# A change to a kernel

A Trainium2 kernel in Tile. Each change is traced through the code before it is run; then its result is given, and at the end why.

## The inputs

From the reference program:

~~~python
D_MODEL = 2048
BATCH = 1
SEQ = 512
DEPTH = 1
D_MIX = D_MODEL
GLA_WIDTH = D_MIX // 2
MLSTM_WIDTH = D_MIX - GLA_WIDTH
GLA_HEADS = 4
MLSTM_HEADS = 4
GLA_DV = GLA_WIDTH // GLA_HEADS
GLA_DK = GLA_DV // 2
MLSTM_DV = MLSTM_WIDTH // MLSTM_HEADS
MLSTM_DQK = MLSTM_DV // 2
GLA_QK = GLA_HEADS * GLA_DK
MLSTM_QK = MLSTM_HEADS * MLSTM_DQK
GLA_LOWRANK = 16
GLA_TAU = 16.0
CONV_WIDTH = 4
CHUNK = 64
D_FF = 4 * D_MODEL
ALPHA = (2.0 * DEPTH) ** 0.25
BETA = (8.0 * DEPTH) ** -0.25
LN_EPS = 1e-5
N_MOD = 6
SPLITS = (GLA_QK, GLA_QK, GLA_WIDTH, GLA_WIDTH, GLA_LOWRANK,
          MLSTM_QK, MLSTM_QK, MLSTM_WIDTH, MLSTM_WIDTH, MLSTM_HEADS, MLSTM_HEADS)
D_IN = sum(SPLITS)
kernel_name = "hybrid_gla_mlstm_deepnorm_adaln"
_first_inputs = setup_inputs
_narrow_inputs = setup_inputs
~~~

The reference program's inputs, by name, type and shape:

~~~text
x: float32 [1, 512, 2048]
c: float32 [1, 2048]
w_ada: float32 [1, 2048, 12288]
b_ada: float32 [1, 12288]
w_in: float32 [1, 2048, 6168]
gla_w_alpha_up: float32 [1, 16, 512]
gla_b_alpha: float32 [1, 512]
gla_norm_g: float32 [1, 1024]
mlstm_conv_w: float32 [1, 4, 1024]
mlstm_conv_b: float32 [1, 1024]
mlstm_b_i: float32 [1, 4]
mlstm_b_f: float32 [1, 4]
mlstm_norm_g: float32 [1, 1024]
w_out: float32 [1, 2048, 2048]
ln1_g: float32 [1, 2048]
ln1_b: float32 [1, 2048]
w_ff1: float32 [1, 2048, 8192]
w_ff2: float32 [1, 8192, 2048]
ln2_g: float32 [1, 2048]
ln2_b: float32 [1, 2048]
~~~

## The kernel

This version passes the check below. Lines that stand in the diff are not repeated here, as marked.

~~~python
import numpy as np
from contextlib import ExitStack
import concourse.bass as bass
import concourse.tile as tile
from concourse import mybir
from concourse.masks import make_identity
from concourse._compat import with_exitstack
F32 = mybir.dt.float32
F32R = mybir.dt.float32r
I32 = mybir.dt.int32
AF = mybir.ActivationFunctionType
ALU = mybir.AluOpType
PSUM = bass.MemoryType.PSUM
P = 128
S = 512
NT = S // P
D = 2048
KT = D // P
DFF = 4 * D
NH = 4
DV = 256
CB = 512
# ... lines 23 to 28 stand in the diff
GQ, GK, GV, GR, GA = 0, 512, 1024, 2048, 3072
MQ, MK, MV, MO, MI = 3088, 3600, 4112, 5136, 6160
SH1, SC1, G1, SH2, SC2, G2 = range(6)
@with_exitstack
def trunk_layer_kernel(
    ctx: ExitStack, tc: tile.TileContext,
    x, c, w_ada, b_ada, w_in, w_alpha, b_alpha, gla_g, conv_w, conv_b,
    b_i, b_f, ml_g, w_out, ln1_g, ln1_b, w_ff1, w_ff2, ln2_g, ln2_b, out,
):
    nc = tc.nc
    V, A, T, G = nc.vector, nc.scalar, nc.tensor, nc.gpsimd
    const = ctx.enter_context(tc.tile_pool(name="const", bufs=1))
    uy = ctx.enter_context(tc.tile_pool(name="uy", bufs=KT))
    strm = ctx.enter_context(tc.tile_pool(name="strm", bufs=3))
    ps = ctx.enter_context(tc.tile_pool(name="ps", bufs=6, space=PSUM))
    pa = ctx.enter_context(tc.tile_pool(name="pa", bufs=2, space=PSUM))
    def mm_bank(name):
        return ps.tile([P, CB], F32, tag="mm", name=name)
    def aux_bank(name):
        return pa.tile([P, CB], F32, tag="aux", name=name)
    ident = const.tile([P, P], F32, name="ident")
    make_identity(nc, ident)
    ones = const.tile([P, P], F32, name="ones")
    G.memset(ones, 1.0)
    neghalf = const.tile([P, 16], F32, name="neghalf")
    G.memset(neghalf, -0.5)
    rows_c = const.tile([KT, P], F32, name="rows_c")
    nc.sync.dma_start(rows_c, c.rearrange("o (j p) -> (o j) p", p=P))
    ctp = aux_bank("ctp")
    T.transpose(ctp[:, :KT], rows_c, ident[:KT, :KT])
    cs = const.tile([P, KT], F32, name="cs")
    A.activation(cs, ctp[:, :KT], AF.Silu)
    def load_cols(name, parts):
        n = sum(r for _, r in parts)
        rt = strm.tile([n, P], F32, tag="raw", bufs=4, name=name + "_r")
        at = 0
        for ap, r in parts:
            nc.scalar.dma_start(rt[at:at + r, :], ap)
            at += r
        tp = aux_bank(name + "_p")
        T.transpose(tp[:, :n], rt, ident[:n, :n])
        ct = const.tile([P, n], F32, name=name + "_c")
        V.tensor_copy(ct, tp[:, :n])
        return ct
    def rows(ap):
        return ap.rearrange("o (j p) -> (o j) p", p=P)
    cA = load_cols("cA", [(rows(b_ada), 96), (rows(b_alpha), 4), (rows(gla_g), 8)])
    cB = load_cols("cB", [(rows(conv_w[0:1]), 8), (rows(conv_w[1:2]), 8),
                          (rows(conv_w[2:3]), 8), (rows(conv_w[3:4]), 8),
                          (rows(conv_b), 8), (rows(ml_g), 8),
                          (rows(ln1_g), KT), (rows(ln1_b), KT)])
    bal_c, glg_c = cA[:, 96:100], cA[:, 100:108]
# ... lines 81 to 137 stand in the diff
        T.matmul(bank, lhsT=wlo[:, t, sl], rhs=uh, start=False, stop=k == last)
    def mm_N(bank, whi, wlo, t, tt, k, act, last):
        uh, ul = act[0][k], act[1][k]
        sl = slice(tt * P, (tt + 1) * P)
# ... lines 142 to 166 stand in the diff
    def tt2k(name, shape=(P, S)):
        return mix.tile(list(shape), F32, tag="t", bufs=TB, name=name)
    gq, gk = [], []
    first = [(GQ, 512), (GK, 256)]
# ... lines 171 to 199 stand in the diff
            G.memset(o[:, 0:pad], 0.0)
        if scale is None:
            A.copy(o[:, pad:pad + S], bank)
        else:
# ... lines 204 to 260 stand in the diff
    G.affine_select(out=maskbig, in_=maskbig, pattern=[[1, P]], compare_op=ALU.is_ge,
                    fill=1e30, base=0, channel_multiplier=-1)
    keep = const.tile([P, P], I32, name="keep")
    keepf = tt2k("keepf", (P, P))
    G.affine_select(out=keepf, in_=ones, pattern=[[1, P]], compare_op=ALU.is_ge,
                    fill=0.0, base=0, channel_multiplier=-1)
    V.tensor_copy(keep, keepf)
    sTb = []
    for i in range(2):
        z = const.tile([P, P], F32, name=f"sT{i}")
        G.memset(z, 0.0)
        sTb.append(z)
    def log_sigmoid(z, name, shape=(P, S)):
        e = tt2k(name + "e", shape)
        A.activation(e, z, AF.Abs)
        A.activation(e, e, AF.Exp, scale=-1.0)
        A.activation(e, e, AF.Ln, bias=1.0)
        o = tt2k(name + "o", shape)
        V.scalar_tensor_tensor(o, z, 0.0, e, ALU.min, ALU.subtract)
        return o
    gss = mix.tile([P, NH, NT], F32, name="gss")
    grs = mix.tile([P, NH, NT], F32, name="grs")
    def gla_head(h):
        zb = aux_bank(f"z{h}")
        T.matmul(zb, lhsT=wal[:, h * P:(h + 1) * P], rhs=gaT, start=True, stop=True)
        z = tt2k(f"gz{h}")
        V.tensor_scalar(z, zb, bal_c[:, h:h + 1], None, ALU.add)
        la = log_sigmoid(z, f"gl{h}")
        V.tensor_scalar(la, la, 1.0 / TAU, None, ALU.mult)
        c64, c128 = tt2k(f"c64_{h}"), tt2k(f"c128_{h}")
        for n in range(8):
            sl = slice(n * 64, n * 64 + 64)
            V.tensor_tensor_scan(c64[:, sl], ones[:, :64], la[:, sl], 0.0, ALU.mult, ALU.add)
        for n in range(NT):
# ... lines 295 to 300 stand in the diff
        A.activation(k2, c64, AF.Exp, scale=-1.0)
        dec = mix.tile([P, NT], F32, tag="dec", bufs=2, name=f"dec{h}")
        A.activation(dec, c128[:, P - 1::P], AF.Exp)
        for n in range(NT):
            A.activation(k3[:, n, :], c64[:, n * P:n * P + 64], AF.Exp, scale=-1.0,
                         bias=c64[:, n * P + 63:n * P + 64])
        V.tensor_tensor(q1, q1, q, ALU.mult)
        V.tensor_tensor(k2, k2, k, ALU.mult)
        V.tensor_tensor(k3, k3, k.rearrange("p (n c) -> p n c", c=P)[:, :, 0:64], ALU.mult)
        e5 = tt2k(f"e5_{h}")
        for n in range(NT):
            sl = slice(n * P, n * P + P)
            A.activation(e5[:, sl], c128[:, sl], AF.Exp, scale=-1.0,
                         bias=c128[:, n * P + P - 1:n * P + P])
        A.activation(c128, c128, AF.Exp)
        q4, k5 = c128, e5
        V.tensor_tensor(k5, e5, k, ALU.mult)
        V.tensor_tensor(q4, c128, q, ALU.mult)
        st = mix.tile([P, 258], F32, tag="st", bufs=4, name=f"gS{h}")
        for n in range(NT):
            sl = slice(n * P, n * P + P)
            sp = aux_bank(f"gs{h}_{n}")
            T.matmul(sp[:, :P], lhsT=k2[:, sl], rhs=q1[:, sl], start=True, stop=True)
            T.matmul(sp[:64, 64:P], lhsT=k3[:, n, :], rhs=q1[:, n * P + 64:n * P + P],
                     start=True, stop=True)
            sT = sTb[(h * NT + n) % 2]
            V.copy_predicated(sT, keep, sp[:, :P])
            v = gv[n][:, h, :DV]
            ob = aux_bank(f"go{h}_{n}")
            T.matmul(ob[:, :DV], lhsT=sT, rhs=v, start=True, stop=n == 0)
            if n:
                T.matmul(ob[:, :DV], lhsT=q4[:, sl], rhs=st[:, :DV], start=False, stop=True)
            yo = y[n][:, h * DV:(h + 1) * DV]
            A.copy(yo, ob[:, :DV])
            A.activation(ob[:, :DV], yo, AF.Square, accum_out=gss[:, h, n:n + 1])
            if n < NT - 1:
                kp = aux_bank(f"gkT{h}_{n}")
                T.transpose(kp[:, :P], k5[:, sl], ident)
                kn = mix.tile([P, P], F32, tag="kn", bufs=2, name=f"gkn{h}_{n}")
                V.tensor_copy(kn, kp[:, :P])
                sb = aux_bank(f"gd{h}_{n}")
                T.matmul(sb[:, :DV], lhsT=kn, rhs=v, start=True, stop=True)
                if n == 0:
                    V.tensor_copy(st[:, :DV], sb[:, :DV])
                else:
                    V.scalar_tensor_tensor(st[:, :DV], st[:, :DV], dec[:, n:n + 1], sb[:, :DV],
                                           ALU.mult, ALU.add)
        V.tensor_scalar(gss[:, h], gss[:, h], 1.0 / DV, EPS, ALU.mult, ALU.add)
# ... lines 349 to 356 stand in the diff
    gc = tt2k("gc", (NH, S))
    for n in range(NT):
        sl = slice(n * P, n * P + P)
        V.tensor_tensor_scan(gc[:, sl], ones[:NH], lf[:, sl], 0.0, ALU.mult, ALU.add)
    V.tensor_tensor(mi, mi, gc, ALU.subtract)
    mrow = mix.tile([NH, S], F32, tag="row", bufs=3, name="mrow")
    wrow = mix.tile([NH, S], F32, tag="row", bufs=3, name="wrow")
    mprev = mix.tile([NH, NT], F32, name="mprev")
    V.memset(mprev[:, 0:1], 0.0)
    for n in range(NT):
        sl = slice(n * P, n * P + P)
        e = n * P + P - 1
        V.tensor_tensor_scan(mrow[:, sl], mi[:, sl], mi[:, sl], mprev[:, n:n + 1],
                             ALU.max, ALU.max)
        if n < NT - 1:
            V.tensor_tensor(mprev[:, n + 1:n + 2], gc[:, e:e + 1], mrow[:, e:e + 1], ALU.add)
        A.activation(wrow[:, sl], mrow[:, sl], AF.Exp, scale=-1.0, bias=mprev[:, n:n + 1])
    V.tensor_tensor(gc, gc, mrow, ALU.add)
    A.activation(gc, gc, AF.Exp, scale=-1.0)
    acol = mix.tile([P, NT, NH], F32, name="acol")
    ecol = mix.tile([P, NT, NH], F32, name="ecol")
    for src, dst, nm in ((mi, acol, "a"), (gc, ecol, "e")):
        tp = aux_bank("tp" + nm)
        for n in range(NT):
            T.transpose(tp[:, n * NH:(n + 1) * NH], src[:, n * P:n * P + P], ident[:NH, :NH])
        V.tensor_copy(dst, tp[:, :NT * NH].rearrange("p (n h) -> p n h", h=NH))
    sel = mix.tile([NH, NH, P], F32, tag="row", bufs=3, name="sel")
    for h in range(NH):
        G.affine_select(out=sel[:, h, :], in_=ones[:NH], pattern=[[0, P]],
# ... lines 386 to 392 stand in the diff
            o = tt2k(f"cv{i}")
            V.tensor_scalar(o, xp[:, 0:S], cvw_c[:, i:i + 1], cvb_c[:, i:i + 1],
                            ALU.mult, ALU.add)
            for j in range(1, 4):
                V.scalar_tensor_tensor(o, xp[:, j:j + S], cvw_c[:, j * 8 + i:j * 8 + i + 1], o,
                                       ALU.mult, ALU.add)
# ... lines 399 to 405 stand in the diff
        mbc = tt2k(f"mbc{h}")
        A.copy(mbc, mb)
        wb = aux_bank(f"wb{h}")
        T.matmul(wb, lhsT=sel[:, h, :], rhs=wrow, start=True, stop=True)
        q, k = mqk[h], mqk[NH + h][:, :S]
        wl = mix.tile([P, NT], F32, tag="wl", bufs=2, name=f"wl{h}")
        V.tensor_copy(wl, wb[:, P - 1::P])
        qw = tt2k(f"qw{h}")
        V.scalar_tensor_tensor(qw, q[:, :S], QSCALE, wb, ALU.mult, ALU.mult)
        wk = mix.tile([P, NT], F32, tag="wk", bufs=2, name=f"wk{h}")
        V.tensor_tensor(wk, acol[:, :, h], mbc[:, P - 1::P], ALU.subtract)
        A.activation(wk, wk, AF.Exp)
        wt = tt2k(f"wt{h}")
        for n in range(NT):
            sl = slice(n * P, n * P + P)
            V.scalar_tensor_tensor(wt[:, sl], mbc[:, sl], acol[:, n, h:h + 1], maskbig,
                                   ALU.subtract, ALU.max)
        A.activation(wt, wt, AF.Exp, scale=-1.0)
        st = mix.tile([P, 258], F32, tag="st", bufs=4, name=f"mC{h}")
        hst = mix.tile([P, NT, 6], F32, tag="hst", bufs=2, name=f"hst{h}")
        hmv = mix.tile([P, NT, 2], F32, tag="hmv", bufs=2, name=f"hmv{h}")
        for n in range(NT):
            sl = slice(n * P, n * P + P)
            sp = aux_bank(f"ms{h}_{n}")
            T.matmul(sp[:, :P], lhsT=k[:, sl], rhs=q[:, sl], start=True, stop=True)
            sT = mix.tile([P, P], F32, tag="msT", bufs=2, name=f"msT{h}_{n}")
            V.scalar_tensor_tensor(sT, sp[:, :P], QSCALE, wt[:, sl], ALU.mult, ALU.mult)
            v = mv[n][:, h, 0:DV + 1]
            ob = aux_bank(f"mo{h}_{n}")
            T.matmul(ob[:, :DV + 1], lhsT=sT, rhs=v, start=True, stop=n == 0)
            if n:
                T.matmul(ob[:, :DV + 1], lhsT=qw[:, sl], rhs=st[:, :DV + 1],
                         start=False, stop=True)
            dd = mix.tile([P, 1], F32, tag="dd", bufs=2, name=f"dd{h}_{n}")
            V.tensor_scalar(dd, ob[:, DV:DV + 1], -1.0, ecol[:, n, h:h + 1],
                            ALU.mult, ALU.max)
            V.tensor_tensor(dd, dd, ob[:, DV:DV + 1], ALU.max)
            V.reciprocal(dd, dd)
            yo = y[n][:, 1024 + h * DV:1024 + (h + 1) * DV]
            V.tensor_scalar(yo, ob[:, :DV], dd, None, ALU.mult)
            V.bn_stats(hst[:, n, :], yo)
            V.bn_aggr(hmv[:, n, :], hst[:, n, :])
            if n < NT - 1:
                kp = aux_bank(f"mkT{h}_{n}")
                T.transpose(kp[:, :P], k[:, sl], ident)
                kn = mix.tile([P, P], F32, tag="kn", bufs=2, name=f"mkn{h}_{n}")
                V.tensor_scalar(kn, kp[:, :P], wk[:, n:n + 1], None, ALU.mult)
                sb = aux_bank(f"md{h}_{n}")
                T.matmul(sb[:, :DV + 1], lhsT=kn, rhs=v, start=True, stop=True)
                if n == 0:
                    V.tensor_copy(st[:, :DV + 1], sb[:, :DV + 1])
                else:
                    V.scalar_tensor_tensor(st[:, :DV + 1], st[:, :DV + 1], wl[:, n:n + 1],
                                           sb[:, :DV + 1], ALU.mult, ALU.add)
        hr = mix.tile([P, NT], F32, tag="hr", bufs=2, name=f"hr{h}")
        V.tensor_scalar(hr, hmv[:, :, 1], EPS, None, ALU.add)
        G.tensor_tensor(hr, hr, neghalf[:, :NT], ALU.pow)
        for n in range(NT):
            yo = y[n][:, 1024 + h * DV:1024 + (h + 1) * DV]
            V.tensor_scalar(yo, yo, hmv[:, n, 0:1], hr[:, n:n + 1], ALU.subtract, ALU.mult)
# ... lines 466 to 472 stand in the diff
            for i in range(2):
                h = 2 * g + i
# ... lines 475 to 491 stand in the diff
        gcol = glg_c[:, k:k + 1] if k < 8 else mlg_c[:, k - 8:k - 7]
# ... lines 493 to 498 stand in the diff
    def bcast_row(col0, name):
        o = ff.tile([P, D], F32, tag="gbc", name=name)
        for b in range(NCB):
            bk = aux_bank(f"{name}{b}")
            for i in range(4):
                k = 4 * b + i
                dg = ff.tile([P, P], F32, tag="dg", bufs=2, name=f"{name}d{k}")
                V.tensor_scalar(dg, ident, mod[:, col0 + k:col0 + k + 1], None, ALU.mult)
                T.matmul(bk[:, i * P:(i + 1) * P], lhsT=ones, rhs=dg, start=True, stop=True)
            A.copy(o[:, b * CB:(b + 1) * CB], bk)
        return o
    def layer_stats(st, name):
        mv_ = ff.tile([P, 2], F32, tag="lmv", bufs=4, name=name + "mv")
        V.bn_aggr(mv_, st)
        rs = ff.tile([P, 1], F32, tag="lrs", bufs=4, name=name + "rs")
        V.tensor_scalar(rs, mv_[:, 1:2], EPS, None, ALU.add)
        G.tensor_tensor(rs, rs, neghalf[:, :1], ALU.pow)
        return mv_[:, 0:1], rs
    g1b = bcast_row(G1 * KT, "g1b")
    z = [ff.tile([P, D], F32, tag="z", bufs=NT, name=f"z{t}") for t in range(NT)]
# ... lines 519 to 553 stand in the diff
        gb = ln_rows(ln1_g, ln1_b, b, f"ln1r{b}")
# ... lines 555 to 612 stand in the diff
_DROP = ("x", "w_ada", "w_in", "gla_w_alpha_up", "mlstm_conv_w", "w_out", "w_ff1", "w_ff2")
def kernel(**inputs):
    import concourse.bacc as bacc
    from concourse.bass_utils import run_bass_kernel_spmd
    nc = bacc.Bacc("TRN2", target_bir_lowering=False, num_devices=1)
    arrays, args = {}, []
    for name in _INS:
        a = np.ascontiguousarray(inputs[name])
        if name in _DROP:
            a = a.reshape(a.shape[1:])
        arrays[f"in_{name}_dram"] = a
        args.append(nc.dram_tensor(f"in_{name}_dram", a.shape, mybir.dt.from_np(a.dtype),
                                   kind="ExternalInput").ap())
    args.append(nc.dram_tensor("out_0_dram", (S, D), F32, kind="ExternalOutput").ap())
    with tile.TileContext(nc) as tc:
        trunk_layer_kernel(tc, *args)
    r = run_bass_kernel_spmd(nc, [arrays], core_ids=[0])
    return r.results[0]["out_0_dram"].reshape(1, S, D)
~~~

## The check

Each version is built for the chip and then run in the instruction-level simulator with its race detector on. The run must end, and the outputs must be finite and agree with the reference within bounds. A version can fail by a data race, a semaphore race, a deadlock, NaN or inf, wrong values, a read of memory that it has not written, or a refusal by the build. The simulator fills memory that was never written with NaN and refuses most reads of bytes that still belong to an earlier tile. Tile gives a tile its slot at its first write; tiles of one tag take their slots in the order in which the code first writes them, while other ready work may be reordered; a deadlock over slots is found when the kernel is built.

## Change 1, to the kernel above

~~~diff
--- before.py
+++ after.py
@@ -23,6 +23,7 @@
 NCB = D // CB
 ALPHA = 2.0 ** 0.25
 EPS = 1e-5
+HC = 8
 TB = 7
 TAU = 16.0
 QSCALE = 128.0 ** -0.5
@@ -81,57 +82,79 @@
     cvw_c, cvb_c, mlg_c = cB[:, 0:32], cB[:, 32:40], cB[:, 40:48]
     l1g_c, l1b_c = cB[:, 48:64], cB[:, 64:80]
     mod = const.tile([P, 96], F32, name="mod")
-    def split(hi, lo, src):
+    def split(hi, lo, src, eng=None):
         A.copy(hi, src)
-        V.tensor_tensor(lo, src, hi, ALU.subtract)
+        (eng or V).tensor_tensor(lo, src, hi, ALU.subtract)
     def raw_unit(src, r0, c0, n, name):
         raw = strm.tile([P, 2, CB], F32, tag="raw", bufs=4, name=name)
         nc.sync.dma_start(raw[:, :, :n],
                           src[r0:r0 + 2 * P, c0:c0 + n].rearrange("(t p) c -> p t c", p=P))
         return raw
-    def w_unit(src, r0, c0, n, name):
+    def w_unit(src, r0, c0, n, name, eng=None):
         raw = raw_unit(src, r0, c0, n, name + "r")
         hi = strm.tile([P, 2, CB], F32R, tag="hi", name=name + "h")
         lo = strm.tile([P, 2, CB], F32R, tag="lo", name=name + "l")
-        split(hi[:, :, :n], lo[:, :, :n], raw[:, :, :n])
+        split(hi[:, :, :n], lo[:, :, :n], raw[:, :, :n], eng)
         return hi, lo
-    def ada_block(v, b):
-        acc = strm.tile([P, CB], F32, tag="aacc", bufs=2, name=f"aacc{v}_{b}")
+    def matvec(src, c0, scal, name):
+        acc = strm.tile([P, CB], F32, tag="aacc", bufs=2, name=name)
         for kp in range(KT // 2):
-            raw = raw_unit(w_ada, kp * 2 * P, v * D + b * CB, CB, f"wa{v}_{b}_{kp}")
+            raw = raw_unit(src, kp * 2 * P, c0, CB, f"{name}_{kp}")
             for t in range(2):
                 k = 2 * kp + t
                 if k == 0:
-                    V.tensor_scalar(acc, raw[:, t, :], cs[:, 0:1], None, ALU.mult)
+                    V.tensor_scalar(acc, raw[:, t, :], scal(0), None, ALU.mult)
                 else:
-                    V.scalar_tensor_tensor(acc, raw[:, t, :], cs[:, k:k + 1], acc,
-                                           ALU.mult, ALU.add)
+                    V.scalar_tensor_tensor(acc, raw[:, t, :], scal(k), acc, ALU.mult, ALU.add)
             yield
-        mp = aux_bank(f"mp{v}_{b}")
+        return acc
+    def to_cols(acc, name):
+        mp = aux_bank(name)
         for i in range(4):
             T.matmul(mp[:, i:i + 1], lhsT=acc[:, i * P:(i + 1) * P], rhs=ones[:, 0:1],
                      start=True, stop=True)
+        return mp[:, :4]
+    def ada_block(v, b):
+        acc = yield from matvec(w_ada, v * D + b * CB, lambda k: cs[:, k:k + 1], f"wa{v}_{b}")
         o = v * KT + b * 4
-        V.tensor_tensor(mod[:, o:o + 4], mp[:, :4], cA[:, o:o + 4], ALU.add)
+        V.tensor_tensor(mod[:, o:o + 4], to_cols(acc, f"mp{v}_{b}"), cA[:, o:o + 4], ALU.add)
         if v in (SC1, SC2):
             V.tensor_scalar(mod[:, o:o + 4], mod[:, o:o + 4], 1.0, None, ALU.add)
         yield
     def modc(v, k):
         return mod[:, v * KT + k:v * KT + k + 1]
+    bqk = const.tile([P, 8], F32, name="bqk")
+    gv_bias = []
     def background():
-        for v in (SC2, SH2, G1):
+        for i, c0 in enumerate((GQ, GK)):
+            acc = yield from matvec(w_in, c0, lambda k: modc(SH1, k), f"bqk{i}")
+            V.tensor_copy(bqk[:, 4 * i:4 * i + 4], to_cols(acc, f"bqkp{i}"))
+        acc = yield from matvec(w_in, GV, lambda k: modc(SH1, k), "bgv")
+        bb = aux_bank("bgvp")
+        T.matmul(bb, lhsT=ones, rhs=acc, start=True, stop=True)
+        for tt in range(NT):
+            o = gv[tt][:, 0:2, 0:DV]
+            V.tensor_tensor(o, o, bb.rearrange("p (h d) -> p h d", d=DV), ALU.add)
+        gv_bias.append(True)
+        yield
+        for v in (G1, SC2, SH2, G2):
             for b in range(NCB):
                 yield from ada_block(v, b)
     bg = background()
-    def bg_step():
-        next(bg, None)
+    def bg_step(n=1):
+        for _ in range(n):
+            next(bg, None)
+    def bg1(kp):
+        bg_step()
+    def bg2(kp):
+        bg_step(3)
     u_hi, u_lo = [None] * KT, [None] * KT
     def uy_tiles(k, name):
         h = uy.tile([P, S], F32R, tag="h", name=f"{name}h{k}")
         l = uy.tile([P, S], F32R, tag="l", name=f"{name}l{k}")
         return h, l
-    def mm_T(bank, whi, wlo, t, j, k, act, last):
-        uh, ul = act[0][k], act[1][k]
+    def mm_T(bank, whi, wlo, t, j, k, act, last, tk=slice(0, S)):
+        uh, ul = act[0][k][:, tk], act[1][k][:, tk]
         sl = slice(j * P, (j + 1) * P)
         T.matmul(bank, lhsT=whi[:, t, sl], rhs=uh, start=k == 0, stop=False)
         T.matmul(bank, lhsT=whi[:, t, sl], rhs=ul, start=False, stop=False)
@@ -142,25 +165,25 @@
         T.matmul(bank, lhsT=uh[:, sl], rhs=whi[:, t, :], start=k == 0, stop=False)
         T.matmul(bank, lhsT=uh[:, sl], rhs=wlo[:, t, :], start=False, stop=False)
         T.matmul(bank, lhsT=ul[:, sl], rhs=whi[:, t, :], start=False, stop=k == last)
-    def group_T(src, c0, name, act, step=None, n=CB):
-        banks = [mm_bank(f"{name}b{j}") for j in range(n // P)]
+    def group_T(src, c0, name, act, step=None, n=CB, banks=None, tk=slice(0, S)):
+        banks = banks or [mm_bank(f"{name}b{j}") for j in range(n // P)]
         for kp in range(KT // 2):
             hi, lo = w_unit(src, kp * 2 * P, c0, n, f"{name}w{kp}")
             for j in range(n // P):
                 for t in range(2):
-                    mm_T(banks[j], hi, lo, t, j, 2 * kp + t, act, KT - 1)
+                    mm_T(banks[j][:, tk], hi, lo, t, j, 2 * kp + t, act, KT - 1, tk)
             if step:
-                step()
+                step(kp)
         return banks
-    def group_N(src, r0, c0, nk, name, act, step=None):
-        banks = [mm_bank(f"{name}b{j}") for j in range(NT)]
+    def group_N(src, r0, c0, nk, name, act, step=None, tts=range(NT)):
+        banks = {tt: mm_bank(f"{name}b{tt}") for tt in tts}
         for kp in range(nk // 2):
             hi, lo = w_unit(src, r0 + kp * 2 * P, c0, CB, f"{name}w{kp}")
-            for tt in range(NT):
+            for tt in tts:
                 for t in range(2):
                     mm_N(banks[tt], hi, lo, t, tt, 2 * kp + t, act, nk - 1)
             if step:
-                step()
+                step(kp)
         return banks
     ypool = tc.alloc_tile_pool(name="ypool", bufs=NT)
     mix = tc.alloc_tile_pool(name="mix", bufs=1)
@@ -171,29 +194,43 @@
     fbanks = [mm_bank(f"f{j}") for j in range(6)]
     act_u = (u_hi, u_lo)
     xr = x.rearrange("(t p) d -> p t d", p=P)
+    xbs = []
+    def u_tile(k, name, shift):
+        xb = xbs[k // 4]
+        i = k % 4
+        tp = aux_bank(f"{name}p{k}")
+        for t in range(NT):
+            T.transpose(tp[:, t * P:(t + 1) * P], xb[:, t, i * P:(i + 1) * P], ident)
+        uf = tt2k(f"{name}f{k}")
+        if shift:
+            A.activation(uf, tp, AF.Identity, bias=modc(SH1, k), scale=modc(SC1, k))
+        else:
+            A.activation(uf, tp, AF.Copy, scale=modc(SC1, k))
+        u_hi[k], u_lo[k] = uy_tiles(k, name)
+        split(u_hi[k], u_lo[k], uf)
     for b in range(NCB):
         xb = ypool.tile([P, NT, CB], F32, tag="y", name=f"xb{b}")
         nc.sync.dma_start(xb, xr[:, :, b * CB:(b + 1) * CB])
-        for v in (SC1, SH1):
-            for _ in ada_block(v, b):
-                pass
+        xbs.append(xb)
+        for _ in ada_block(SC1, b):
+            pass
         for i in range(4):
-            k = 4 * b + i
-            tp = aux_bank(f"xT{k}")
-            for t in range(NT):
-                T.transpose(tp[:, t * P:(t + 1) * P], xb[:, t, i * P:(i + 1) * P], ident)
-            uf = tt2k(f"uf{k}")
-            V.tensor_scalar(uf, tp, modc(SC1, k), modc(SH1, k), ALU.mult, ALU.add)
-            u_hi[k], u_lo[k] = uy_tiles(k, "u")
-            split(u_hi[k], u_lo[k], uf)
+            u_tile(4 * b + i, "xs", False)
         for kp in (2 * b, 2 * b + 1):
             jb = 0
             for c0, n in first:
-                hi, lo = w_unit(w_in, kp * 2 * P, c0, n, f"f{c0}_{kp}")
+                hi, lo = w_unit(w_in, kp * 2 * P, c0, n, f"f{c0}_{kp}", G)
                 for j in range(n // P):
                     for t in range(2):
                         mm_T(fbanks[jb + j], hi, lo, t, j, 2 * kp + t, act_u, KT - 1)
                 jb += n // P
+    def shifts():
+        for b in range(NCB):
+            yield from ada_block(SH1, b)
+    sh = shifts()
+    def sh_step(kp):
+        for _ in range(3):
+            next(sh, None)
     def evac_qk(bank, name, scale=None, pad=0):
         o = mix.tile([P, 516], F32, tag="qk", bufs=8, name=name)
         if pad:
@@ -204,57 +241,56 @@
             A.activation(o[:, pad:pad + S], bank, AF.Copy, scale=scale)
         return o
     for h in range(NH):
-        gq.append(evac_qk(fbanks[h], f"gq{h}", QSCALE))
+        gq.append(evac_qk(fbanks[h], f"gq{h}"))
     for h in range(2):
         gk.append(evac_qk(fbanks[4 + h], f"gk{h}"))
-    for j, bk in enumerate(group_T(w_in, GK + 256, "gk", act_u, bg_step, 256)):
+    for j, bk in enumerate(group_T(w_in, GK + 256, "gk", act_u, sh_step, 256)):
         gk.append(evac_qk(bk, f"gk{2 + j}"))
-    def narrow(t):
-        return t.rearrange("p a b -> p (a b)")[:, :KT * 24].rearrange("p (k c) -> p k c", c=24)
-    wg = narrow(strm.tile([P, 2, CB], F32, tag="raw", bufs=4, name="wg"))
-    wg_hi = narrow(strm.tile([P, 2, CB], F32R, tag="hi", name="wg_hi"))
-    wg_lo = narrow(strm.tile([P, 2, CB], F32R, tag="lo", name="wg_lo"))
+    def v_tiles(name):
+        vt = [mix.tile([P, NH, 258], F32, tag="v", bufs=NT, name=f"{name}{t}") for t in range(NT)]
+        for t in vt:
+            G.memset(t[:, :, 256:258], 1.0)
+        return vt
+    def proj_v(c0, name, vt, gs, step):
+        for g in gs:
+            banks = group_N(w_in, 0, c0 + g * CB, KT, f"{name}{g}", act_u, step)
+            for tt in range(NT):
+                A.copy(vt[tt][:, 2 * g:2 * g + 2, 0:DV],
+                       banks[tt].rearrange("p (h d) -> p h d", d=DV))
+    gv = v_tiles("gv")
+    proj_v(GV, "gv", gv, (0,), sh_step)
+    for _ in sh:
+        pass
+    for k in range(KT):
+        u_tile(k, "u", True)
+    wg = strm.tile([P, 2, CB], F32, tag="raw", bufs=4, name="wg")
+    wgr = wg.rearrange("p a b -> p (a b)")[:, :KT * 24].rearrange("p (k c) -> p k c", c=24)
     with nc.allow_non_contiguous_dma(reason="narrow gate columns"):
-        nc.scalar.dma_start(wg[:, :, 0:16], w_in[:, GA:GA + 16].rearrange("(k p) c -> p k c", p=P))
-        nc.scalar.dma_start(wg[:, :, 16:24], w_in[:, MI:MI + 8].rearrange("(k p) c -> p k c", p=P))
-    split(wg_hi, wg_lo, wg)
+        nc.scalar.dma_start(wgr[:, :, 0:16], w_in[:, GA:GA + 16].rearrange("(k p) c -> p k c", p=P))
+        nc.scalar.dma_start(wgr[:, :, 16:24], w_in[:, MI:MI + 8].rearrange("(k p) c -> p k c", p=P))
     gbank = mm_bank("gates")
-    for tt in range(NT):
-        o = gbank[:, tt * 24:(tt + 1) * 24]
-        sl = slice(tt * P, (tt + 1) * P)
-        for k in range(KT):
-            T.matmul(o, lhsT=u_hi[k][:, sl], rhs=wg_hi[:, k, :], start=k == 0, stop=False)
-            T.matmul(o, lhsT=u_hi[k][:, sl], rhs=wg_lo[:, k, :], start=False, stop=False)
-            T.matmul(o, lhsT=u_lo[k][:, sl], rhs=wg_hi[:, k, :], start=False, stop=k == KT - 1)
-    gat = mix.tile([P, NT, 24], F32, name="gat")
-    V.tensor_copy(gat, gbank[:, :NT * 24].rearrange("p (t c) -> p t c", c=24))
-    def gate_T(c0, n, name, tag):
-        tp = aux_bank(name + "_p")
-        for tt in range(NT):
-            T.transpose(tp[:n, tt * P:(tt + 1) * P], gat[:, tt, c0:c0 + n], ident)
-        o = mix.tile([n, S], F32, tag=tag, bufs=TB if tag == "t" else 3, name=name)
-        V.tensor_copy(o, tp[:n])
-        return o
-    gaT = gate_T(0, 16, "gaT", "row")
+    for half in range(2):
+        ghi = strm.tile([P, 8, P], F32R, tag="hi", name=f"ghi{half}")
+        glo = strm.tile([P, 8, P], F32R, tag="lo", name=f"glo{half}")
+        G.memset(ghi.bitcast(F32), 0.0)
+        G.memset(glo.bitcast(F32), 0.0)
+        ks = slice(half * 8, half * 8 + 8)
+        for a, b_, o in ((0, 16, 0), (16, 20, 32), (20, 24, 64)):
+            split(ghi[:, :, o:o + b_ - a], glo[:, :, o:o + b_ - a], wgr[:, ks, a:b_])
+        for k in range(8):
+            mm_T(gbank, ghi, glo, k, 0, half * 8 + k, act_u, KT - 1)
+    gall = mix.tile([P, S], F32, tag="row", bufs=3, name="gall")
+    A.copy(gall, gbank)
+    gaT = gall[:16]
     wal = mix.tile([16, S], F32, tag="row", bufs=3, name="wal")
     nc.scalar.dma_start(wal, w_alpha)
     bif = mix.tile([NH, 2], F32, name="bif")
     with nc.allow_non_contiguous_dma(reason="eight values"):
         nc.scalar.dma_start(bif[:, 0:1], b_i.rearrange("o h -> h o"))
         nc.scalar.dma_start(bif[:, 1:2], b_f.rearrange("o h -> h o"))
-    def v_tiles(name):
-        vt = [mix.tile([P, NH, 258], F32, tag="v", bufs=NT, name=f"{name}{t}") for t in range(NT)]
-        for t in vt:
-            G.memset(t[:, :, 256:258], 1.0)
-        return vt
-    def proj_v(c0, name, vt):
-        for g in range(2):
-            banks = group_N(w_in, 0, c0 + g * CB, KT, f"{name}{g}", act_u, bg_step)
-            for tt in range(NT):
-                A.copy(vt[tt][:, 2 * g:2 * g + 2, 0:DV],
-                       banks[tt].rearrange("p (h d) -> p h d", d=DV))
-    gv = v_tiles("gv")
-    proj_v(GV, "gv", gv)
+    proj_v(GV, "gv", gv, (1,), bg2)
+    while not gv_bias:
+        bg_step()
     y = [ypool.tile([P, D], F32, tag="y", name=f"y{t}") for t in range(NT)]
     maskbig = const.tile([P, P], F32, name="maskbig")
     G.memset(maskbig, 0.0)
@@ -295,6 +331,8 @@
             sl = slice(n * P, n * P + P)
             V.tensor_tensor_scan(c128[:, sl], ones, la[:, sl], 0.0, ALU.mult, ALU.add)
         q, k = gq[h][:, :S], gk[h][:, :S]
+        V.tensor_scalar(q, q, bqk[:, h:h + 1], QSCALE, ALU.add, ALU.mult)
+        V.tensor_scalar(k, k, bqk[:, 4 + h:5 + h], None, ALU.add)
         q1, k2 = tt2k(f"q1_{h}"), tt2k(f"k2_{h}")
         k3 = mix.tile([P, NT, 64], F32, tag="k3", bufs=2, name=f"k3_{h}")
         A.activation(q1, c64, AF.Exp)
@@ -349,8 +387,9 @@
         G.tensor_tensor(grs[:, h], gss[:, h], neghalf[:, :NT], ALU.pow)
     for h in range(NH):
         gla_head(h)
-    mi = gate_T(16, 4, "miT", "t")
-    mf = gate_T(20, 4, "mfT", "t")
+    mi, mf = tt2k("mi", (NH, S)), tt2k("mf", (NH, S))
+    A.copy(mi, gall[32:36])
+    A.copy(mf, gall[64:68])
     V.tensor_scalar(mi, mi, bif[:, 0:1], None, ALU.add)
     V.tensor_scalar(mf, mf, bif[:, 1:2], None, ALU.add)
     lf = log_sigmoid(mf, "lf", (NH, S))
@@ -386,7 +425,7 @@
                         compare_op=ALU.is_equal, fill=0.0, base=-h, channel_multiplier=1)
     mqk = []
     for g, c0 in enumerate((MQ, MK)):
-        banks = group_T(w_in, c0, f"mqk{g}", act_u, bg_step)
+        banks = group_T(w_in, c0, f"mqk{g}", act_u, bg1)
         for h in range(NH):
             i = g * NH + h
             xp = evac_qk(banks[h], f"mx{i}", pad=3)
@@ -399,7 +438,7 @@
             A.activation(xp[:, 0:S], o, AF.Silu)
             mqk.append(xp)
     mv = v_tiles("mv")
-    proj_v(MV, "mv", mv)
+    proj_v(MV, "mv", mv, (0, 1), bg1)
     def mlstm_head(h):
         mb = aux_bank(f"mb{h}")
         T.matmul(mb, lhsT=sel[:, h, :], rhs=mrow, start=True, stop=True)
@@ -466,7 +505,7 @@
     for h in range(NH):
         mlstm_head(h)
     for g in range(2):
-        banks = group_N(w_in, 0, GR + g * CB, KT, f"gr{g}", act_u, bg_step)
+        banks = group_N(w_in, 0, GR + g * CB, KT, f"gr{g}", act_u, bg1)
         for tt in range(NT):
             sg = tt2k(f"sr{g}_{tt}")
             A.activation(sg, banks[tt], AF.Silu)
@@ -475,17 +514,8 @@
                 yo = y[tt][:, h * DV:(h + 1) * DV]
                 V.scalar_tensor_tensor(yo, yo, grs[:, h, tt:tt + 1], sg[:, i * DV:(i + 1) * DV],
                                        ALU.mult, ALU.mult)
-    for g in range(2):
-        banks = group_N(w_in, 0, MO + g * CB, KT, f"mo{g}", act_u, bg_step)
-        for tt in range(NT):
-            sg = tt2k(f"so{g}_{tt}")
-            A.activation(sg, banks[tt], AF.Sigmoid)
-            yo = y[tt][:, 1024 + g * CB:1024 + (g + 1) * CB]
-            V.tensor_tensor(yo, yo, sg, ALU.mult)
-    for _ in bg:
-        pass
     y_hi, y_lo = [None] * KT, [None] * KT
-    for k in range(KT):
+    def yT(k):
         tp = aux_bank(f"yT{k}")
         for t in range(NT):
             T.transpose(tp[:, t * P:(t + 1) * P], y[t][:, k * P:(k + 1) * P], ident)
@@ -493,6 +523,21 @@
         y_hi[k], y_lo[k] = uy_tiles(k, "y")
         A.activation(y_hi[k], tp, AF.Copy, scale=gcol)
         V.scalar_tensor_tensor(y_lo[k], tp, gcol, y_hi[k], ALU.mult, ALU.subtract)
+    def mo_step(kp):
+        bg_step()
+        if kp % 2 == 1:
+            for k in range(2 * kp - 2, 2 * kp + 2):
+                if k < 12:
+                    yT(k)
+    for g in range(2):
+        banks = group_N(w_in, 0, MO + g * CB, KT, f"mo{g}", act_u, mo_step if g else bg1)
+        for tt in range(NT):
+            sg = tt2k(f"so{g}_{tt}")
+            A.activation(sg, banks[tt], AF.Sigmoid)
+            yo = y[tt][:, 1024 + g * CB:1024 + (g + 1) * CB]
+            V.tensor_tensor(yo, yo, sg, ALU.mult)
+    for k in range(12, KT):
+        yT(k)
     mix.release()
     ypool.release()
     ff = ctx.enter_context(tc.tile_pool(name="ff", bufs=1))
@@ -519,35 +564,46 @@
     st1 = [ff.tile([P, NCB, 6], F32, tag="lst", bufs=NT, name=f"st1_{t}") for t in range(NT)]
     for t in range(NT):
         nc.scalar.dma_start(z[t], x[t * P:(t + 1) * P, :])
-    for b in range(NCB):
+    ab = ff.tile([P, 2, KT], F32, name="ab")
+    v_hi, v_lo = [None] * KT, [None] * KT
+    def out_proj(b, tts):
         cs_ = slice(b * CB, (b + 1) * CB)
-        banks = group_N(w_out, 0, b * CB, KT, f"wo{b}", (y_hi, y_lo))
-        for tt in range(NT):
+        banks = group_N(w_out, 0, b * CB, KT, f"wo{b}_{tts[0]}", (y_hi, y_lo), bg1, tts)
+        for tt in tts:
             tmp = ff.tile([P, CB], F32, tag="tmp", bufs=3, name=f"ot{b}_{tt}")
             V.tensor_tensor(tmp, banks[tt], g1b[:, cs_], ALU.mult)
             V.scalar_tensor_tensor(z[tt][:, cs_], z[tt][:, cs_], ALPHA, tmp, ALU.mult, ALU.add)
             V.bn_stats(st1[tt][:, b, :], z[tt][:, cs_])
-    for t in range(NT):
-        mu, rs = layer_stats(st1[t], f"l1_{t}")
-        V.tensor_scalar(z[t], z[t], mu, rs, ALU.subtract, ALU.mult)
-    ab = ff.tile([P, 2, KT], F32, name="ab")
+    def norm1(tts):
+        for t in tts:
+            mu, rs = layer_stats(st1[t], f"l1_{t}")
+            V.tensor_scalar(z[t], z[t], mu, rs, ALU.subtract, ALU.mult)
+        tk = slice(tts[0] * P, (tts[-1] + 1) * P)
+        n = len(tts) * P
+        for k in range(KT):
+            tp = aux_bank(f"zT{tts[0]}_{k}")
+            for i, t in enumerate(tts):
+                T.transpose(tp[:, i * P:(i + 1) * P], z[t][:, k * P:(k + 1) * P], ident)
+            uf = ff.tile([P, CB], F32, tag="tmp", bufs=3, name=f"u2f{tts[0]}_{k}")
+            A.activation(uf[:, :n], tp[:, :n], AF.Identity, bias=ab[:, 1, k:k + 1],
+                         scale=ab[:, 0, k:k + 1])
+            if v_hi[k] is None:
+                v_hi[k], v_lo[k] = uy_tiles(k, "v")
+            split(v_hi[k][:, tk], v_lo[k][:, tk], uf[:, :n])
+        return tk
+    for b in range(NCB - 1):
+        out_proj(b, list(range(NT)))
+    out_proj(NCB - 1, [0, 1])
     V.tensor_tensor(ab[:, 0], l1g_c, mod[:, SC2 * KT:(SC2 + 1) * KT], ALU.mult)
     V.tensor_tensor(ab[:, 1], l1b_c, mod[:, SC2 * KT:(SC2 + 1) * KT], ALU.mult)
     V.tensor_tensor(ab[:, 1], ab[:, 1], mod[:, SH2 * KT:(SH2 + 1) * KT], ALU.add)
-    v_hi, v_lo = [None] * KT, [None] * KT
-    for k in range(KT):
-        tp = aux_bank(f"zT{k}")
-        for t in range(NT):
-            T.transpose(tp[:, t * P:(t + 1) * P], z[t][:, k * P:(k + 1) * P], ident)
-        uf = ff.tile([P, S], F32, tag="tmp", bufs=3, name=f"u2f{k}")
-        V.tensor_scalar(uf, tp, ab[:, 0, k:k + 1], ab[:, 1, k:k + 1], ALU.mult, ALU.add)
-        v_hi[k], v_lo[k] = uy_tiles(k, "v")
-        split(v_hi[k], v_lo[k], uf)
+    out_proj(NCB - 1, [2, 3])
+    for _ in bg:
+        pass
     def ln_rows(g_ap, b_ap, b, name):
         gb = strm.tile([P, 2, CB], F32, tag="raw", bufs=4, name=name)
         for i, ap in enumerate((g_ap, b_ap)):
-            nc.sync.dma_start(gb[:, i, :], ap[:, b * CB:(b + 1) * CB].partition_broadcast(P)
-                              if False else ap[0:1, b * CB:(b + 1) * CB].broadcast_to([P, CB]))
+            nc.sync.dma_start(gb[:, i, :], ap[0:1, b * CB:(b + 1) * CB].broadcast_to([P, CB]))
         return gb
     def x2_block(b):
         cs_ = slice(b * CB, (b + 1) * CB)
@@ -555,58 +611,82 @@
         for t in range(NT):
             V.tensor_tensor(z[t][:, cs_], z[t][:, cs_], gb[:, 0, :], ALU.mult)
             V.tensor_tensor(z[t][:, cs_], z[t][:, cs_], gb[:, 1, :], ALU.add)
-    def g2_blocks():
+    act_v = (v_hi, v_lo)
+    def evac_h(bank, ft, h_hi, h_lo):
+        r = ff.tile([P, S], F32, tag="tmp", bufs=3, name=f"r{ft}")
+        A.activation(r, bank, AF.Relu)
+        hh = ff.tile([P, S], F32R, tag="hh", bufs=HC, name=f"hh{ft}")
+        hl = ff.tile([P, S], F32R, tag="hl", bufs=HC, name=f"hl{ft}")
+        V.tensor_tensor(r, r, r, ALU.mult)
+        split(hh, hl, r)
+        h_hi.append(hh)
+        h_lo.append(hl)
+    def ff1(ft0, nt, h_hi, h_lo):
+        for g in range(nt // 4):
+            ft = ft0 + 4 * g
+            banks = group_T(w_ff1, ft * P, f"f1_{ft}", act_v)
+            for j in range(4):
+                evac_h(banks[j], ft + j, h_hi, h_lo)
+    st2 = [ff.tile([P, NCB, 6], F32, tag="lst", bufs=NT, name=f"st2_{t}") for t in range(NT)]
+    def add_ff2(bank, tt, b, first, last):
+        cs_ = slice(b * CB, (b + 1) * CB)
+        tmp = ff.tile([P, CB], F32, tag="tmp", bufs=3, name=f"ft{tt}_{b}")
+        zs = z[tt][:, cs_]
+        V.tensor_tensor(tmp, bank, g2b[:, cs_], ALU.mult)
+        V.scalar_tensor_tensor(zs, zs, ALPHA if first else 1.0, tmp, ALU.mult, ALU.add)
+        if last:
+            V.bn_stats(st2[tt][:, b, :], zs)
+    def ff2(ft0, nt, h_hi, h_lo):
         for b in range(NCB):
-            yield from ada_block(G2, b)
-    g2it = g2_blocks()
-    def g2_step():
-        next(g2it, None)
-        next(g2it, None)
-    st2 = [ff.tile([P, NCB, 6], F32, tag="lst", bufs=NT, name=f"st2_{t}") for t in range(NT)]
-    HC = 8
-    NCH = DFF // P // HC
-    g2b = None
-    for ch in range(NCH):
+            banks = group_N(w_ff2, ft0 * P, b * CB, nt, f"f2_{ft0}_{b}", (h_hi, h_lo))
+            for tt in range(NT):
+                add_ff2(banks[tt], tt, b, ft0 == 0, False)
+    h_hi, h_lo = [], []
+    tk = norm1([0, 1])
+    banks = group_T(w_ff1, 0, "f1a", act_v, tk=tk)
+    tk = norm1([2, 3])
+    group_T(w_ff1, 0, "f1b", act_v, banks=banks, tk=tk)
+    for j in range(4):
+        evac_h(banks[j], j, h_hi, h_lo)
+    g2b = bcast_row(G2 * KT, "g2b")
+    ff1(4, 4, h_hi, h_lo)
+    for b in range(NCB):
+        x2_block(b)
+    ff2(0, HC, h_hi, h_lo)
+    NF = DFF // P
+    for ft in range(HC, NF - HC, HC):
         h_hi, h_lo = [], []
-        for g in range(HC // 4):
-            banks = group_T(w_ff1, (ch * HC + g * 4) * P, f"f1_{ch}_{g}", (v_hi, v_lo), g2_step)
-            for j in range(4):
-                r = ff.tile([P, S], F32, tag="tmp", bufs=3, name=f"r{ch}_{g}_{j}")
-                A.activation(r, banks[j], AF.Relu)
-                hh = ff.tile([P, S], F32R, tag="hh", bufs=HC, name=f"hh{ch}_{g}_{j}")
-                hl = ff.tile([P, S], F32R, tag="hl", bufs=HC, name=f"hl{ch}_{g}_{j}")
-                V.tensor_tensor(r, r, r, ALU.mult)
-                split(hh, hl, r)
-                h_hi.append(hh)
-                h_lo.append(hl)
-            if ch == 0:
-                for b in (2 * g, 2 * g + 1):
-                    x2_block(b)
-        if ch == 0:
-            for _ in g2it:
-                pass
-            g2b = bcast_row(G2 * KT, "g2b")
-        for b in range(NCB):
-            cs_ = slice(b * CB, (b + 1) * CB)
-            banks = group_N(w_ff2, ch * HC * P, b * CB, HC, f"f2_{ch}_{b}", (h_hi, h_lo))
-            for tt in range(NT):
-                tmp = ff.tile([P, CB], F32, tag="tmp", bufs=3, name=f"ft{ch}_{b}_{tt}")
-                zs = z[tt][:, cs_]
-                V.tensor_tensor(tmp, banks[tt], g2b[:, cs_], ALU.mult)
-                V.scalar_tensor_tensor(zs, zs, ALPHA if ch == 0 else 1.0, tmp,
-                                       ALU.mult, ALU.add)
-                if ch == NCH - 1:
-                    V.bn_stats(st2[tt][:, b, :], zs)
+        ff1(ft, HC, h_hi, h_lo)
+        ff2(ft, HC, h_hi, h_lo)
+    h_hi, h_lo = [], []
+    ff1(NF - 8, 8, h_hi, h_lo)
+    ff2(NF - 8, 4, h_hi[:4], h_lo[:4])
+    w2 = {}
+    for b in range(NCB):
+        for i in range(2):
+            raw = raw_unit(w_ff2, (NF - 4 + 2 * i) * P, b * CB, CB, f"wl{b}_{i}")
+            for t in range(2):
+                w2[b, 2 * i + t] = uy_tiles(f"{b}_{2 * i + t}", "wl")
+                split(*w2[b, 2 * i + t], raw[:, t, :])
     gbs = [ln_rows(ln2_g, ln2_b, b, f"ln2r{b}") for b in range(NCB)]
     for t in range(NT):
+        sl = slice(t * P, (t + 1) * P)
+        for b in range(NCB):
+            bank = mm_bank(f"fl{t}_{b}")
+            for k in range(4):
+                wh, wl_ = w2[b, k]
+                hh, hl = h_hi[4 + k][:, sl], h_lo[4 + k][:, sl]
+                T.matmul(bank, lhsT=hh, rhs=wh, start=k == 0, stop=False)
+                T.matmul(bank, lhsT=hh, rhs=wl_, start=False, stop=False)
+                T.matmul(bank, lhsT=hl, rhs=wh, start=False, stop=k == 3)
+            add_ff2(bank, t, b, False, True)
         mu, rs = layer_stats(st2[t], f"l2_{t}")
         for b in range(NCB):
             cs_ = slice(b * CB, (b + 1) * CB)
             zs = z[t][:, cs_]
-            V.tensor_scalar(zs, zs, mu, rs, ALU.subtract, ALU.mult)
-            V.tensor_tensor(zs, zs, gbs[b][:, 0, :], ALU.mult)
-            V.tensor_tensor(zs, zs, gbs[b][:, 1, :], ALU.add)
-        nc.sync.dma_start(out[t * P:(t + 1) * P, :], z[t])
+            V.scalar_tensor_tensor(zs, zs, mu, gbs[b][:, 0, :], ALU.subtract, ALU.mult)
+            V.scalar_tensor_tensor(zs, zs, rs, gbs[b][:, 1, :], ALU.mult, ALU.add)
+            nc.sync.dma_start(out[t * P:(t + 1) * P, cs_], zs)
 _INS = ["x", "c", "w_ada", "b_ada", "w_in", "gla_w_alpha_up", "gla_b_alpha", "gla_norm_g",
         "mlstm_conv_w", "mlstm_conv_b", "mlstm_b_i", "mlstm_b_f", "mlstm_norm_g", "w_out",
         "ln1_g", "ln1_b", "w_ff1", "w_ff2", "ln2_g", "ln2_b"]
~~~

### Trace

1. Inventory, in diff order.
   - `HC = 8` moves to module level.
   - `split` and `w_unit` gain `eng`. `ada_block` is cut into `matvec` (tag `aacc`, 2 bufs) and `to_cols` (aux bank).
   - `bqk` [P,8] and `gv_bias` are new. `background` does two q/k bias vectors, one v bias, then `ada_block` over `(G1, SC2, SH2, G2)`. Steps come from `bg1`, `bg2`.
   - `mm_T`, `group_T` gain `tk`; `group_N` gains `tts` and returns a dict.
   - The first loop builds unshifted `xs` tiles; `shifts()` computes SH1 later; `u_tile(k, "u", True)` rebuilds u in the `h`/`l` tags.
   - The gates use padded weights in `hi`/`lo`, one bank, and `gall` (tag `row`).
   - `gla_head` adds `bqk`. `mi`, `mf` are copies from partitions 32 and 64.
   - `yT` runs inside the last `mo` group.
   - `out_proj`, `norm1`, `ab`, and the drain `for _ in bg` are reordered.
   - FF is split; the last four ff tiles use `w2` in `uy` tags. The output goes out per block.

2. First loop. `xbs` holds four tiles of tag `y` with 4 slots, so all four stay alive for the second `u_tile` pass; the `y` tiles come later and wait for those transposes. For block b, `ada_block(SC1, b)` writes mod columns 4b..4b+3 of SC1 before `u_tile(4b+i)` reads `modc(SC1, k)`. The scale-only form `A.activation(uf, tp, AF.Copy, scale=modc(SC1, k))` has the same operand kinds as the printed `y_hi` line with `scale=gcol`. `G.tensor_tensor(lo, src, hi, ...)` has only SBUF operands, so the Trainium skill's rule that GpSimd cannot reach PSUM is kept.

3. Is SH1 complete when it is read? `shifts()` has 4 blocks, each 8 yields from `matvec` plus one: 36. `sh_step` runs 3 per kp over the 8 kps of `gk` (24) and of `gv0` (24). That reaches 36, and `for _ in sh: pass` stands before `u_tile(k, "u", True)`. Every later `modc(SH1, k)`, in `background`, follows it. Closed by that drain.

4. The algebra of the bias. `gq`, `gk` and `gv` group 0 are made from unshifted tiles; `matvec(w_in, c0, modc(SH1))` gives W^T·shift per partition, and `to_cols` or the `ones` matmul sums the partitions. q becomes (q+b)·QSCALE, and `evac_qk(fbanks[h], f"gq{h}")` no longer scales. `gv[:, 0:2]` gets its bias once; group 1 is projected from shifted u. Consistent.

5. Gates. `ghi` is [P,8,128], 1024 elements like [2,512]. Both halves are zeroed, then columns 0..15, 32..35 and 64..67 are filled. `mm_T(gbank, ghi, glo, k, 0, half * 8 + k, ...)` starts at k=0 and stops at 15. All 128 rows are written before `A.copy(gall, gbank)`. In tag `row`, with the order gall, wal, mrow, wrow, sel, gall's slot is reused only after the `mf` copy. The memset through `bitcast(F32)` on an F32R tile is a form on which the Trainium skill does not say anything; it stays a small build risk.

6. Run `background` by hand, since `mod` columns for G1, SC2, SH2 are now filled piecemeal. Each matvec yields `KT // 2` = 8 times. Calls 1..24 cover the three bias matvecs; call 25 adds the v bias, sets `gv_bias`, and yields. `proj_v(GV, "gv", gv, (1,), bg2)` makes 8×3 = 24 calls; `while not gv_bias` makes call 25. So the ada blocks start at the next call, at 9 calls each: G1 needs 36, SC2 needs 72, SH2 needs 108, G2 needs 144.

7. Calls after that:
   - `mqk`: two groups of 8, total 16.
   - `proj_v(MV, ..., (0, 1), bg1)`: 16, total 32.
   - `gr`: 16, total 48.
   - `mo`: g=0 by `bg1`, g=1 by `mo_step`, which calls `bg_step()` once per kp: 16, total 64.
   - `bcast_row(G1 * KT, "g1b")` then reads G1, complete at 36. That read is fine.
   - `out_proj(b, ...)` for b = 0, 1, 2: `group_N` with nk=16 gives 8 steps each, 24, total 88.
   - `out_proj(NCB - 1, [0, 1])`: 8, total 96.

8. At 96 calls the `ab` lines come:
   `V.tensor_tensor(ab[:, 1], ab[:, 1], mod[:, SH2 * KT:(SH2 + 1) * KT], ALU.add)`.
   Does 96 cover SH2? SC2 ended at 72; SH2 block 0 ends at 81, block 1 at 90, and block 2 is at its sixth matvec yield. The write `V.tensor_tensor(mod[:, o:o + 4], to_cols(...), ...)` for o = SH2·16+8 happens in the block's ninth call, number 99, and for o = SH2·16+12 in call 108. Columns 8..15 of SH2 are therefore not yet written in the code's order.

9. Could some other call fill them? The drain `for _ in bg: pass` stands after `out_proj(NCB - 1, [2, 3])`, which itself only reaches 104. Every other `next` on `bg` is inside `bg_step`, and the groups listed are all that pass a `bg` step; the omitted stretches stand in the diff. The old code drained `bg` before the y transposes; that line was removed. Tile orders accesses as traced, so the later mod writes become writes after this read, and no reordering puts them before it. `mod` is a const tile with its own bytes and no memset, so those 8 columns hold the simulator's NaN fill. `ab[:, 1, 8:16]` would carry NaN into `norm1`'s `bias=ab[:, 1, k:k + 1]`.

10. The remaining places, briefly. `f1a` fills columns 0..255 of four banks and `f1b` columns 256..511 with a new `start`. Per the Trainium skill's PSUM page this clears bits over the bank but not data, and the first half is already complete, so its sums survive. `w2` takes 16 `uy` pairs after v's last reader in `ff1(NF - 8, 8, ...)`. `gbs` takes four `raw` slots after the `w2` splits. `h_hi[4..7]` stay live in HC=8 slots. For G2, `bcast_row(G2 * KT, "g2b")` comes after the drain, so it is complete.

11. Weighing. The `ab` read is certain on every schedule: 96 calls against 108 needed. It is the first fault met at run time. It is a read of never-written bytes whose value would be NaN; the root is the unwritten read, with the NaN report as the alternative name. The F32R memset is only a minor possibility before it. The forecast is failure by reading SH2 columns 8..15 of `mod` before anything writes them.

Verdict before the run: it reads memory that it has not written, or goes out of bounds (chance of passing: 4 in 100).

### Result

The version read memory that it had not written, or went out of bounds.

~~~text
RuntimeError: Attempt to read data for sbuf tensor mod_106 (id: 15) accessed memory that's partially uninitialized
~~~

## Trying a fix

Steps 6 to 9 found this fault: the message's partially uninitialized sbuf tensor `mod_106` is `mod`, whose SH2 columns 8..15 are unwritten after 96 of 108 calls. A repair must finish SH2 before the `ab` lines; moving them below the drain leaves the stepping intact.

~~~diff
--- before.py
+++ after.py
@@ -595,10 +595,10 @@
         out_proj(b, list(range(NT)))
     out_proj(NCB - 1, [0, 1])
+    out_proj(NCB - 1, [2, 3])
+    for _ in bg:
+        pass
     V.tensor_tensor(ab[:, 0], l1g_c, mod[:, SC2 * KT:(SC2 + 1) * KT], ALU.mult)
     V.tensor_tensor(ab[:, 1], l1b_c, mod[:, SC2 * KT:(SC2 + 1) * KT], ALU.mult)
     V.tensor_tensor(ab[:, 1], ab[:, 1], mod[:, SH2 * KT:(SH2 + 1) * KT], ALU.add)
-    out_proj(NCB - 1, [2, 3])
-    for _ in bg:
-        pass
     def ln_rows(g_ap, b_ap, b, name):
         gb = strm.tile([P, 2, CB], F32, tag="raw", bufs=4, name=name)
~~~

The drain runs all remaining `ada_block` steps, so every SC2 and SH2 column is written before `ab` reads it, and `norm1`, the first reader of `ab`, comes later still. No tile or slot is added, and the order of first writes within each shared tag stays the same. The remaining risk is a later fault that the stop hid: the split `f1a`/`f1b` banks, or the `w2` tail. Both hold when counted by hand, so a pass is likely. Chance of passing: 88 in 100.

The patched version passed the check.

The run confirms the reordering: with the `ab` lines below the drain, the whole check passes, though the patched version was not run on a chip. It cures the fault, since all SC2 and SH2 columns are now written first. It gives up the place of the three small `ab` instructions ahead of `out_proj(NCB - 1, [2, 3])`. `g1b` is still protected only by a count, 64 calls against 36 needed. The run does not test that margin.

## Why change 1 failed

The rule comes from the code: a producer stepped by count must have written every byte that a consumer reads before that consumer is traced, because Tile keeps the traced order of a read and a later write to the same bytes. Before the change, `for _ in bg:` ahead of the y transposes protected the `ab` lines whatever the count. On a chip (not run) those columns hold whatever lay there, since the writes come after the read; the result would be wrong.

The trace in hindsight. The forecast was right. Steps 6 to 9 decided it, and recounted they agree with the code. The failing result shows that the build accepted the program as far as a simulated read, so step 5's doubt about the memset through `bitcast(F32)` is settled as regards the build. The NaN that step 9 followed into `norm1` was never reached: the read itself was refused, as step 11 ranked it. Step 9 relied on the omitted stretches standing in the diff. The patched version then passed with only the order of the `ab` lines changed, so nothing else in change 1 fails this check.

To carry over. Where a change removes or moves the full drain of a background generator, reorders what it produces or changes how often it is stepped, count the calls made before each consumer and compare them with the call that writes the last column read.
